# A change to a kernel

A Trainium2 kernel in Tile. Each change is traced through the code before it is run; then its result is given, and at the end why.

## The inputs

From the reference program:

~~~python
D_MODEL = 2048
BATCH = 1
SEQ = 256
DEPTH = 1
DEC_BATCH = 8
DEC_SEQ = 8
PAST_LEN = 2048
PAGE_SIZE = 128
N_META = 16
EPS = 1e-6
SSD_INNER = D_MODEL
SSD_HEADDIM = 64
SSD_HEADS = SSD_INNER // SSD_HEADDIM
SSD_GROUPS = 4
SSD_STATE = 128
SSD_CONV = 4
SSD_CHUNK = 128
SSD_CONV_DIM = SSD_INNER + 2 * SSD_GROUPS * SSD_STATE
POOL_WIDTH = D_MODEL
POOL_WINDOWS = (2, 4, 8, 16)
POOL_GROUPS = 4
POOL_GROUP_WIDTH = POOL_WIDTH // POOL_GROUPS
POOL_MAX = 16
N_BRANCH = 2
OFF_Z_SSD = 0
OFF_XBC = OFF_Z_SSD + SSD_INNER
OFF_DT = OFF_XBC + SSD_CONV_DIM
OFF_Z_POOL = OFF_DT + SSD_HEADS
OFF_U_POOL = OFF_Z_POOL + POOL_WIDTH
OFF_GATES = OFF_U_POOL + POOL_WIDTH
D_IN_PROJ = OFF_GATES + N_BRANCH * D_MODEL
kernel_name = "hybrid_ssd_pool_gated_decode_step"
_first_inputs = setup_inputs
_narrow_inputs = setup_inputs
~~~

The reference program's inputs, by name, type and shape:

~~~text
x_prompt: float32 [1, 256, 2048]
x_sample: float32 [8, 8, 2048]
state_conv: float32 [1, 8, 3, 3072]
state_ssm: float32 [1, 8, 32, 64, 128]
state_pool: float32 [1, 8, 15, 2048]
meta_tokens: float32 [16, 2048]
norm_w: float32 [1, 2048]
w_in: float32 [1, 2048, 13344]
conv_w: float32 [1, 4, 3072]
conv_b: float32 [1, 3072]
dt_bias: float32 [1, 32]
a_log: float32 [1, 32]
d_skip: float32 [1, 32]
ssd_norm_w: float32 [1, 2048]
w_proj_ssd: float32 [1, 2048, 2048]
pool_mix_w: float32 [1, 4, 512, 512]
pool_mix_b: float32 [1, 4, 512]
pool_scale: float32 [1, 2048]
w_proj_pool: float32 [1, 2048, 2048]
w_out: float32 [1, 2048, 2048]
final_norm_w: float32 [2048]
~~~

## The kernel

This version passes the check below. Parts that the changes do not touch are left out, as marked.

~~~python
from contextlib import ExitStack
import concourse.bass as bass
import concourse.tile as tile
from concourse import mybir
F32 = mybir.dt.float32
F32R = mybir.dt.float32r
AF = mybir.ActivationFunctionType
ALU = mybir.AluOpType
PSUM = bass.MemoryType.PSUM
DRAM = bass.MemoryType.DRAM
D = 2048
NMETA, SEQ, NSEQ, DEC = 16, 256, 8, 8
NP_, NS = NMETA + SEQ, NSEQ * DEC
T = NP_ + NS
TV = SEQ + NS
KT = 16
G, HPG, HD, NST = 4, 8, 64, 128
NH = G * HPG
EPS = 1e-6
RAWW = 3 + NP_ + NSEQ * (3 + DEC)
ACCW = RAWW - 3
UW = NP_ + NSEQ * (15 + DEC)
HW = 1024
TOK = ((0, 128), (128, 128), (256, 80))
CBC = ((0, 16, 272), (256, 128, 272), (400, 256, 336))
CBW = 480
CB2 = 400
NU0 = 8
NACC, NTR = 3, 3
SSD_AT, SSD_STEP = 52, 24
ULO = (14, 12, 8, 0)
_PC = {}
# ... lines 33 to 38 left out
def _units():
# ... lines 40 to 46 left out
    us = lambda g: [("u", 4 * g + i) for i in range(4)]
# ... lines 48 to 53 left out
def hybrid_step(tc, ctx, io):
    nc = tc.nc
    V, S, PE, GP, SY = nc.vector, nc.scalar, nc.tensor, nc.gpsimd, nc.sync
    cp = ctx.enter_context(tc.tile_pool(name="const", bufs=1))
    wp = ctx.enter_context(tc.tile_pool(name="wp", bufs=4))
    sp = ctx.enter_context(tc.tile_pool(name="slots", bufs=1))
    tp = ctx.enter_context(tc.tile_pool(name="tp", bufs=2))
    ps = ctx.enter_context(tc.tile_pool(name="ps", bufs=2, space=PSUM))
# ... lines 62 to 70 left out
    extra = {}
    def pool_of(tag):
        return sp if tag[0] == "s" else extra["p"]
    def drop(*names):
        for n in names:
            free_slots.append(live.pop(n))
# ... lines 77 to 80 left out
    ones = cp.tile([128, 128], F32, name="ones")
    cmask = cp.tile([128, CBW], F32, name="cmask")
    umask = cp.tile([96, 4], F32, name="umask")
    ddU = cp.tile([96, 2, NH], F32, name="ddU")
    sconv = cv.tile([128, 24, 24], F32, name="sconv", bufs=1)
    dtt = cp.tile([128, 3, NH], F32, name="dtt")
    act_ = cp.tile([128, 3, NH], F32, name="acum")
    dend = cp.tile([128, 3, NH], F32, name="dend")
    pbs = cp.tile([128, 16], F32, name="pbs")
    def pc(name, i):
        o, _ = _PC[name]
        return par[:, o + i:o + i + 1]
    sched = {}
    now = [0]
    def at(q, f):
        assert q >= now[0]
        sched.setdefault(q, []).append(f)
    def later(d, f):
        at(now[0] + d, f)
    def tick(q):
        now[0] = q
        for f in sched.pop(q, ()):
            f()
        now[0] = q + 1
    raws = {}
    def load_w(i, h):
        t = wp.tile([128, HW], F32, tag="raw", name=f"raw{i}_{h}")
# ... lines 108 to 129 stand in the diff
    nload = [0]
    def load_to(n):
        while nload[0] < min(n, len(halves)):
            load_w(*halves[nload[0]])
            nload[0] += 1
    start = ExitStack()
    s0 = start.enter_context(tc.tile_pool(name="start", bufs=1))
    wdt = s0.tile([128, KT, NH], F32, name="wdt")
    xg = [slot(f"x{q}", [128, 4, T]) for q in range(4)]
    sq = [slot(f"sq{q}", [128, 4, T]) for q in range(4)]
    wh = [s0.tile([128, 4, T], F32R, name=f"wh{q}") for q in range(4)]
    wl = [s0.tile([128, 4, T], F32R, name=f"wl{q}") for q in range(4)]
    SY.dma_start(out=xg[0], in_=io["xT"][:, 0:4, :])
    S.dma_start(out=par, in_=io["par"])
    S.dma_start(out=wdt, in_=io["wdt"])
# ... lines 145 to 150 left out
    V.tensor_tensor(out=wdt, in0=wdt, in1=par[:, o:o + 16].unsqueeze(2).to_broadcast([128, KT, NH]), op=ALU.mult)
    def half_k(acc, w, kk, bh, bl, n, first, last):
        hi, lo = w
# ... lines 154 to 158 left out
    acc0 = ps.tile([128, 512], F32, tag="acc", name="acc0", bufs=NACC)
    for q in range(4):
# ... lines 161 to 170 left out
        for k in range(4 * q, 4 * q + 4):
            half_k(acc0, whl[0, q // 2], k % 8, wh[q][:, k % 4, :], wl[q][:, k % 4, :], T, k == 0, k == 15)
        if q == 1:
            GP.tensor_tensor(out=sq[0], in0=sq[0], in1=sq[1], op=ALU.add)
        if q > 0:
            r = sq[q if q > 1 else 0]
            GP.tensor_tensor(out=r[:, 0:2, :], in0=r[:, 0:2, :], in1=r[:, 2:4, :], op=ALU.add)
            GP.tensor_tensor(out=r[:, 0, :], in0=r[:, 0, :], in1=r[:, 1, :], op=ALU.add)
    GP.dma_start(out=sconv, in_=io["sconv"])
    GP.dma_start(out=ident, in_=io["ident"])
    GP.dma_start(out=cmask, in_=io["cmask"])
    GP.dma_start(out=umask, in_=io["umask"])
    rstd = tp.tile([128, T], F32, tag="rstd", name="rstd", bufs=1)
    draw = s0.tile([128, T], F32, name="draw")
    drawT = cp.tile([128, 3, NH], F32, name="drawT")
    def rstd_make():
# ... lines 187 to 193 stand in the diff
            xh.append(slot(f"xh{q}", [128, 4, T], F32R))
            xl.append(slot(f"xl{q}", [128, 4, T], F32R))
    def draw_turn():
        pt = ps.tile([128, 512], F32, tag="tr", name="ps_dt", bufs=NTR)
        for i, (t0, n) in enumerate(TOK):
            PE.transpose(pt[:n, 128 * i:128 * i + 128], draw[:, t0:t0 + n], ident)
        V.memset(drawT, 0.0)
        for i, (t0, n) in enumerate(TOK):
            V.tensor_reduce(out=drawT[:n, i, :], in_=pt[:n, 128 * i:128 * i + 128].rearrange("p (c h) -> p h c", c=4),
                            axis=mybir.AxisListType.X, op=ALU.add)
    xh, xl = [], []
    def xnorm(k):
        q, c = divmod(k, 4)
        x = xg[q][:, c, :]
        V.scalar_tensor_tensor(out=x, in0=x, scalar=pc("norm_w", k), in1=rstd, op0=ALU.mult, op1=ALU.mult)
        def low():
            GP.tensor_tensor(out=xl[q][:, c, :], in0=x, in1=xh[q][:, c, :].bitcast(F32), op=ALU.subtract)
            if c == 3:
                drop(f"x{q}")
# ... lines 213 to 216 left out
    xs = {}
    prompt = lambda a: a[:, 0:NP_]
    def conv(c, acc, dst, raw=False):
# ... lines 220 to 222 left out
        GP.tensor_copy(out=rs[:, :, 0:3], in_=sconv[:, c, :].rearrange("p (b j) -> p b j", b=NSEQ))
# ... lines 224 to 227 left out
        else:
            S.activation(r[:, 3:3 + NP_], acc[:, 0:NP_], AF.Copy)
            S.activation(rs[:, :, 3:], v(acc), AF.Copy)
        GP.dma_start(out=io["oconv"][c], in_=r[:, NP_:RAWW])
        a = cv.tile([128, ACCW], F32, tag="cacc", name=f"cacc{c}")
        def first():
            S.activation(a, r[:, 0:ACCW], AF.Identity, bias=pc("conv_b", c), scale=pc("conv_w", 4 * c))
        def taps():
            for k in range(1, 4):
                V.scalar_tensor_tensor(out=a, in0=r[:, k:k + ACCW], scalar=pc("conv_w", 4 * c + k), in1=a,
                                       op0=ALU.mult, op1=ALU.add)
        def silu():
            S.activation(dst[:, 0:NP_], a[:, 0:NP_], AF.Silu)
            S.activation(dst[:, NP_:T].rearrange("p (b j) -> p b j", b=NSEQ), samp(a), AF.Silu)
        if raw:
            later(1, first)
# ... lines 244 to 250 stand in the diff
    def dt_chain():
        pm = slot("pm", [128, 3, T])
        sm = slot("sm", [128, 3, T])
        GP.dma_start(out=pm, in_=io["pmask"])
        GP.dma_start(out=sm, in_=io["smask"])
        wk = slot("dtw", [128, 4, T])
        dT = wk[0:32, 0, :]
        dd, ddT, ddR = wk[:, 1, 0:32], wk[0:32, 1, 32:112], wk[0:32, 1, 128:320]
        wk2 = wk[:, 2:4, :].rearrange("p a b -> p (a b)").rearrange("p (n c h) -> p n c h", c=3, h=NH)
        x, e, z, z2, q, dA, ea = (wk2[:, n] for n in range(7))
# ... lines 261 to 263 left out
        V.tensor_tensor(out=x, in0=drawT, in1=bias.unsqueeze(1).to_broadcast([128, 3, NH]), op=ALU.add)
        V.scalar_tensor_tensor(out=e, in0=x, scalar=-1.0, in1=x, op0=ALU.mult, op1=ALU.max)
        S.activation(e, e, AF.Exp, scale=-1.0)
        V.tensor_scalar(out=z, in0=e, scalar1=2.0, scalar2=None, op0=ALU.add)
        V.reciprocal(out=z, in_=z)
        V.tensor_tensor(out=z, in0=z, in1=e, op=ALU.mult)
        V.tensor_tensor(out=z2, in0=z, in1=z, op=ALU.mult)
        V.tensor_scalar(out=q, in0=z2, scalar1=2.0 / 15, scalar2=2.0 / 13, op0=ALU.mult, op1=ALU.add)
        for k in (11, 9, 7, 5, 3, 1):
            V.tensor_tensor(out=q, in0=q, in1=z2, op=ALU.mult)
            V.tensor_scalar(out=q, in0=q, scalar1=2.0 / k, scalar2=None, op0=ALU.add)
        V.tensor_tensor(out=q, in0=q, in1=z, op=ALU.mult)
        V.scalar_tensor_tensor(out=dtt, in0=x, scalar=0.0, in1=q, op0=ALU.max, op1=ALU.add)
        o, w = _PC["a_log"]
        S.activation(ea, par[:, o:o + w], AF.Exp)
        for i in range(3):
            V.scalar_tensor_tensor(out=dA[:, i, :], in0=dtt[:, i, :], scalar=-1.0, in1=ea, op0=ALU.mult, op1=ALU.mult)
        def pe():
            pt2 = ps.tile([128, 512], F32, tag="tr", name="ps_cum", bufs=NTR)
            pq = ps.tile([128, 512], F32, tag="tr", name="ps_cumT", bufs=NTR)
            for j, mk in enumerate((pm, sm)):
                for i, (t0, n) in enumerate(TOK):
                    for s, (s0, sn) in enumerate(TOK):
                        PE.matmul(pt2[:n, 96 * j + 32 * i:96 * j + 32 * i + 32], lhsT=mk[:sn, s, t0:t0 + n],
# ... lines 288 to 310 stand in the diff
    ssd = {}
    ydone = set()
    def ssd_stages_of(g):
        sd = ssd["p"]
        Bg, Cg = Bs[:, g, :], Cs[:, g, :]
        st = {}
        h0 = g * HPG
        def bc_load(hf):
            b = sd.tile([128, 4, T], F32, tag="bc", name=f"bc{g}_{hf}", bufs=1)
            GP.dma_start(out=b, in_=acT[h0 + 4 * hf:h0 + 4 * hf + 4, :].partition_broadcast(128))
            st["bc", hf] = b
        def hin_load(q):
            t = sd.tile([128, 2, 512], F32, tag="hin", name=f"hin{g}_{q}", bufs=4)
            SY.dma_start(out=t, in_=io["ssmT"][2 * q:2 * q + 2, :, 512 * g:512 * g + 512].rearrange("b n f -> n b f"))
            st["hin", q] = t
        def s_load():
            bc_load(0)
        def s_cb():
            p = ps.tile([128, 512], F32, tag="tr", name=f"ps_cb{g}", bufs=NTR)
# ... lines 330 to 349 stand in the diff
            for c in range(4):
                GP.tensor_copy(out=r[:, c], in_=rep3(xs[g][:, c, NP_:T]))
            st["rep"] = r.rearrange("p c a r t -> p c a (r t)")
        def s_bu():
            pb = ps.tile([128, 512], F32, tag="tr", name=f"ps_bu{g}", bufs=NTR)
            for hb in range(2):
# ... lines 356 to 368 stand in the diff
                t0, n = TOK[i]
# ... lines 370 to 390 stand in the diff
                m = sd.tile([128, 2, CBW], F32, tag="M", name=f"M{g}_{pr}", bufs=3)
                b = st["bc", pr // 2]
                for e in range(2):
                    hh = 2 * pr + e
                    for i, (t0, n) in enumerate(TOK):
                        o, lo, hi = CBC[i]
# ... lines 397 to 418 stand in the diff
                x = v8(st["xdt"][:n, i, :])
                GP.tensor_tensor(out=x, in0=x, in1=dend[:n, i, h0:h0 + HPG].unsqueeze(2).to_broadcast([n, HPG, HD]), op=ALU.mult)
        def s_pstate():
            p = ps.tile([128, 512], F32, tag="st", name=f"ps_st{g}")
# ... lines 423 to 430 stand in the diff
                m = st["M", c]
                for i, (t0, n) in enumerate(TOK):
                    o, a, b = CBC[i]
                    for e in range(2):
                        hh = 2 * c + e
# ... lines 436 to 443 stand in the diff
                p = ps.tile([128, 512], F32, tag="st", name=f"ps_yo{g}_{hb}")
                for j in range(4):
                    b = 4 * hb + j
                    PE.matmul(p[32 * j:32 * j + 32, :], lhsT=Cg[:, NP_ + 32 * hb:NP_ + 32 * hb + 32],
# ... lines 448 to 454 stand in the diff
            def f():
                p = ps.tile([128, 512], F32, tag="tr", name=f"ps_yt{g}_{hb}", bufs=NTR)
# ... lines 457 to 471 stand in the diff
            E = st["E"][:, :, DEC * b + DEC - 1:DEC * b + DEC].to_broadcast([128, HPG, HD])
            GP.tensor_tensor(out=hv, in0=hv, in1=E, op=ALU.mult)
        def s_new(b):
            def f():
# ... lines 476 to 495 stand in the diff
    def z_evac(m, acc):
        g, c = divmod(m, 4)
        assert g in ydone
# ... lines 499 to 529 stand in the diff
        u = extra["t"].tile([128, UW], F32, tag="u", name=f"u{m}")
        us = u[:, NP_:].rearrange("p (b j) -> p b j", b=NSEQ)
        GP.dma_start(out=us[:, :, 0:15], in_=io["spool"][m].rearrange("p (b j) -> p b j", b=NSEQ))
        lo = ULO[g]
# ... lines 534 to 558 stand in the diff
            pool["z", g] = slot(f"zp{g}", [128, 4, TV])
        S.activation(pool["z", g][:, c, :], acc[:, 0:TV], AF.Silu)
    ph, pl_ = {}, {}
    def mix_evac(g, c, acc):
        m = 4 * g + c
# ... lines 564 to 576 stand in the diff
        S.activation(t, acc[:, 0:TV], AF.Sigmoid)
        gates[m] = t
    def br_evac(m, acc):
        q, c = divmod(m, 4)
        if c == 0:
            m1[q] = slot(f"m1{q}", [128, 4, TV])
        V.tensor_tensor(out=m1[q][:, c, :], in0=acc[:, 0:TV], in1=gates.pop(m), op=ALU.mult)
    def gp_evac(m, acc):
        q, c = divmod(m, 4)
        if c == 0:
            gpv[q] = slot(f"gp{q}", [128, 4, TV])
        S.activation(gpv[q][:, c, :], acc[:, 0:TV], AF.Sigmoid)
    def bp_evac(m, acc):
        q, c = divmod(m, 4)
        if c == 0:
            mh[q] = slot(f"mh{q}", [128, 4, TV], F32R)
            ml[q] = slot(f"ml{q}", [128, 4, TV], F32R)
# ... lines 594 to 601 stand in the diff
    fin = {}
    def wo_evac(m, acc):
# ... lines 604 to 620 stand in the diff
            fin["ps"] = [ps.tile([128, 512], F32, tag="tr", name=f"ps_fin{i}", bufs=NTR) for i in range(3)]
        for i, (t0, n) in enumerate(VT):
            PE.matmul(fin["ps"][i][:n, 0:1], lhsT=fin[which][:, t0:t0 + n], rhs=ones[:, 0:1], start=first, stop=not first)
    def xoper(k, full):
        a = slice(0, T) if full else slice(NMETA, T)
        return xh[k // 4][:, k % 4, a], xl[k // 4][:, k % 4, a]
    def oper(hs, ls, k):
        return hs[k // 4][:, k % 4, :], ls[k // 4][:, k % 4, :]
    def quarter_mm(i, qq, acc, kind, idx):
        w = whl[i, qq // 2]
        n = TV
        for kk in range(4 * (qq % 2), 4 * (qq % 2) + 4):
            if kind == "mix":
# ... lines 634 to 643 left out
            else:
                lo = {"B": 0, "C": 0, "xs": 0, "u": ULO[idx // 4]}.get(kind, NMETA)
# ... lines 646 to 649 left out
        if qq % 2:
            whl.pop((i, qq // 2))
    V.tensor_tensor(out=pbs, in0=par[:, _PC["pool_mix_b"][0]:_PC["pool_mix_b"][0] + 16],
                    in1=par[:, _PC["pool_scale"][0]:_PC["pool_scale"][0] + 16], op=ALU.mult)
    def evac(i, kind, idx, acc):
        if kind == "B":
            conv(16 + idx, acc, Bs[:, idx, :], i < NU0)
        elif kind == "C":
            conv(20 + idx, acc, Cs[:, idx, :], i < NU0)
        elif kind == "xs":
            if idx % 4 == 0:
                xs[idx // 4] = slot(f"xs{idx // 4}", [128, 4, T])
            conv(idx, acc, xs[idx // 4][:, idx % 4, :])
# ... lines 663 to 681 stand in the diff
        free_slots.extend(f"x{j}" for j in range(10))
        extra["t"] = ctx.enter_context(tc.tile_pool(name="tp2", bufs=2))
# ... lines 684 to 690 stand in the diff
        if i == NU0:
            start.close()
            ssd["p"] = scope.enter_context(tc.tile_pool(name="ssd", bufs=1))
            for g in range(G):
                for d, f in ssd_stages_of(g):
                    at(SSD_AT + SSD_STEP * g + d, f)
        if (kind, idx) == ("gs", 0):
            late()
        if (kind, idx) == ("u", 0):
            drop(*[n for q in range(4) for n in (f"yh{q}", f"yl{q}")])
        if (kind, idx) == ("bp", 0):
            drop(*[n for q in range(4) for n in (f"xh{q}", f"xl{q}")])
        if (kind, idx) == ("wo", 0):
            drop(*[n for q in range(4) for n in (f"ph{q}", f"pl{q}")])
            for q in range(4):
                hn[q] = slot(f"hn{q}", [128, 4, TV])
# ... lines 707 to 731 stand in the diff
    for i, (t0, n) in enumerate(VT):
        V.tensor_scalar(out=v[:n, i:i + 1], in0=fin["ps"][i][:n, 0:1], scalar1=1.0 / D, scalar2=EPS, op0=ALU.mult, op1=ALU.add)
    S.activation(t, v, AF.Sqrt)
    V.reciprocal(out=r, in_=t)
    V.tensor_tensor(out=t, in0=r, in1=r, op=ALU.mult)
    V.scalar_tensor_tensor(out=t, in0=t, scalar=-0.5, in1=v, op0=ALU.mult, op1=ALU.mult)
    V.scalar_tensor_tensor(out=r, in0=t, scalar=1.5, in1=r, op0=ALU.add, op1=ALU.mult)
    dg = tp.tile([128, 3, 128], F32, tag="dg", name="dg", bufs=1)
    p = ps.tile([128, 512], F32, tag="st", name="ps_r")
    for i, (t0, n) in enumerate(VT):
        V.tensor_scalar(out=dg[:n, i, :n], in0=ident[:n, :n], scalar1=r[:n, i:i + 1], scalar2=None, op0=ALU.mult)
        PE.matmul(p[:, t0:t0 + n], lhsT=ones[:n, :], rhs=dg[:n, i, :n], start=True, stop=True)
    rb = tp.tile([128, TV], F32, tag="t2", name="rb")
    S.activation(rb, p[:, :TV], AF.Copy)
# ... lines 746 to 750 left out
def _masks():
# ... lines 752 to 757 left out
    pm = np.where(same & (a <= t), 1.0, 0.0)
    cen = np.where((t >= mid) & (a > mid) & (a <= t), 1.0, 0.0) - np.where((t < mid) & (a > t) & (a <= mid), 1.0, 0.0)
    pm = np.where((seg[:, None] < 0) & (seg[None, :] < 0), cen, pm)
    sm = np.where(same & (a > t), 1.0, 0.0)
# ... lines 762 to 764 left out
        for i, (t0, n) in enumerate(TOK):
# ... lines 766 to 768 left out
    for i, (t0, n) in enumerate(TOK):
        o, lo, hi = CBC[i]
# ... lines 771 to 773 left out
def kernel(**inputs):
# ... lines 775 to 788 left out
        "zp": tiles(w_in[:, 5152:7200]), "u": tiles(w_in[:, 7200:9248]), "gs": tiles(w_in[:, 9248:11296]),
        "gp": tiles(w_in[:, 11296:13344]), "br": tiles(a["w_proj_ssd"][0]), "bp": tiles(a["w_proj_pool"][0]),
        "wo": tiles(a["w_out"][0]),
# ... lines 792 to 808 left out
    pm, sm, cm, um = _masks()
# ... lines 810 to 815 left out
    io = {k: nc.dram_tensor(k, v.shape, F32, kind="ExternalInput").ap() for k, v in ins.items()}
    io.update({k: nc.dram_tensor(k, v, F32, kind="ExternalOutput").ap() for k, v in outs.items()})
# ... lines 818 to 834 left out
~~~

## The check

Each version is built for the chip and then run in the instruction-level simulator with its race detector on. The run must end, and the outputs must be finite and agree with the reference within bounds. A version can fail by a data race, a semaphore race, a deadlock, NaN or inf, wrong values, a read of memory that it has not written, or a refusal by the build. The simulator fills memory that was never written with NaN and refuses most reads of bytes that still belong to an earlier tile. Tile gives a tile its slot at its first write; tiles of one tag take their slots in the order in which the code first writes them, while other ready work may be reordered; a deadlock over slots is found when the kernel is built. The race detector takes semaphore waits and drains, with what follows from them, as order. Queue order serves between TensorE's matmuls and transposes, except in the row-tile case below; on another engine it does not order a compute instruction's write after an earlier compute instruction's read, whatever the distance. It also counts as data races, when nothing orders them, two engines on one PSUM bank and 32-partition quadrant, reads included; two matmuls from different row tiles of one tiling mode into one bank and quadrant; and two Pool instructions in which different Q7 cores both read or both write the same 16 partitions, the cores being counted from each operand's start partition. A wait on an engine's compute instruction covers its earlier compute instructions. Most reads of SBUF or PSUM bytes last written under another tensor's name are refused, padding included.

## Change 1, to the kernel above

~~~diff
--- before.py
+++ after.py
@@ -108,22 +108,31 @@
         SY.dma_start(out=t, in_=io["wall"][i, h])
         raws[i, h] = t
     whl = {}
-    def prep(i, h):
-        r = raws.pop((i, h))
+    def prep_hi(i, h):
+        r = raws[i, h]
         hi = wp.tile([128, HW], F32R, tag="hi", name=f"hi{i}_{h}")
+        S.activation(hi, r, AF.Copy)
+        whl[i, h] = hi
+    def prep_lo(i, h):
+        r, hi = raws.pop((i, h)), whl[i, h]
         lo = wp.tile([128, HW], F32R, tag="lo", name=f"lo{i}_{h}")
-        S.activation(hi, r, AF.Copy)
         V.tensor_tensor(out=lo, in0=r, in1=hi.bitcast(F32), op=ALU.subtract)
         whl[i, h] = (hi, lo)
+    def prep(i, h):
+        prep_hi(i, h)
+        prep_lo(i, h)
     def rsqrt(out, ss, n, name):
-        v = tp.tile([128, n], F32, tag="nv", bufs=1, name=f"nv{name}")
-        t = tp.tile([128, n], F32, tag="nt", bufs=1, name=f"nt{name}")
-        V.tensor_scalar(out=v, in0=ss, scalar1=n_scale[name[0]], scalar2=EPS, op0=ALU.mult, op1=ALU.add)
-        S.activation(t, v, AF.Sqrt)
-        V.reciprocal(out=out, in_=t)
-        V.tensor_tensor(out=t, in0=out, in1=out, op=ALU.mult)
-        V.scalar_tensor_tensor(out=t, in0=t, scalar=-0.5, in1=v, op0=ALU.mult, op1=ALU.mult)
-        V.scalar_tensor_tensor(out=out, in0=t, scalar=1.5, in1=out, op0=ALU.add, op1=ALU.mult)
+        v = tp.tile([128, n], F32, tag="nv", name=f"nv{name}", bufs=1)
+        t = tp.tile([128, n], F32, tag="nt", name=f"nt{name}", bufs=1)
+        def f1():
+            V.tensor_scalar(out=v, in0=ss, scalar1=n_scale[name[0]], scalar2=EPS, op0=ALU.mult, op1=ALU.add)
+            S.activation(t, v, AF.Sqrt)
+        def f2():
+            V.reciprocal(out=out, in_=t)
+            V.tensor_tensor(out=t, in0=out, in1=out, op=ALU.mult)
+            V.scalar_tensor_tensor(out=t, in0=t, scalar=-0.5, in1=v, op0=ALU.mult, op1=ALU.mult)
+            V.scalar_tensor_tensor(out=out, in0=t, scalar=1.5, in1=out, op0=ALU.add, op1=ALU.mult)
+        return f1, f2
     n_scale = {"i": 1.0 / D, "g": 1.0 / 512, "f": 1.0 / D}
     NU = len(UNITS)
     halves = [(i, h) for i in range(NU) for h in range(2)]
@@ -187,7 +196,8 @@
         pst = ps.tile([128, 512], F32, tag="st", name="ps_rms")
         for q in (0, 2, 3):
             PE.matmul(pst[:, :T], lhsT=ones, rhs=sq[q][:, 0, :], start=(q == 0), stop=(q == 3))
-        rsqrt(rstd, pst[:, :T], T, "i")
+        for f in rsqrt(rstd, pst[:, :T], T, "i"):
+            f()
         V.tensor_tensor(out=draw, in0=psd[:, :T], in1=rstd, op=ALU.mult)
         drop("sq0", "sq1", "sq2", "sq3")
         for q in range(4):
@@ -244,7 +254,7 @@
         else:
             first()
         later(2 if raw else 1, taps)
-        later(4 if raw else 3, silu)
+        later(3 if raw else 2, silu)
     def samp(a):
         return bass.AP(a.tensor, a.offset + NP_ + 3, [a.ap[0], [11, NSEQ], [1, DEC]])
     acT = dr.tile([NH, T], F32, name="acT")
@@ -288,23 +298,27 @@
                                   rhs=dA[:sn, s, :], start=(s == 0), stop=(s == 2))
             for s, (s0, sn) in enumerate(TOK):
                 PE.matmul(pq[:32, :T], lhsT=dA[:sn, s, :], rhs=pm[:sn, s, :], start=(s == 0), stop=(s == 2))
-            V.tensor_copy(out=dT, in_=pq[:32, :T])
-            GP.dma_start(out=acT, in_=dT)
-            for i, (t0, n) in enumerate(TOK):
-                V.tensor_copy(out=act_[:n, i, :], in_=pt2[:n, 32 * i:32 * i + 32])
-                S.activation(dend[:n, i, :], pt2[:n, 96 + 32 * i:128 + 32 * i], AF.Exp)
-            V.tensor_tensor(out=dd[:80], in0=dtt[:80, 2, :], in1=dend[:80, 2, :], op=ALU.mult)
+            def post():
+                V.tensor_copy(out=dT, in_=pq[:32, :T])
+                for i, (t0, n) in enumerate(TOK):
+                    V.tensor_copy(out=act_[:n, i, :], in_=pt2[:n, 32 * i:32 * i + 32])
+                    S.activation(dend[:n, i, :], pt2[:n, 96 + 32 * i:128 + 32 * i], AF.Exp)
+            later(1, post)
+            later(2, lambda: GP.dma_start(out=acT, in_=dT))
+            later(3, lambda: V.tensor_tensor(out=dd[:80], in0=dtt[:80, 2, :], in1=dend[:80, 2, :], op=ALU.mult))
         def pe2():
             p = ps.tile([128, 512], F32, tag="tr", name="ps_dd", bufs=NTR)
             PE.transpose(p[:32, 0:80], dd[:80], ident[:80, :80])
-            V.tensor_copy(out=ddT, in_=p[:32, 0:80])
-            GP.tensor_copy(out=ddR.rearrange("p (a r t) -> p a r t", a=2, r=3), in_=rep3(ddT[:, 16:80]))
+            later(1, lambda: V.tensor_copy(out=ddT, in_=p[:32, 0:80]))
+            later(2, lambda: GP.tensor_copy(out=ddR.rearrange("p (a r t) -> p a r t", a=2, r=3), in_=rep3(ddT[:, 16:80])))
         def pe3():
             p = ps.tile([128, 512], F32, tag="tr", name="ps_ddU", bufs=NTR)
             for hb in range(2):
                 PE.transpose(p[:96, 32 * hb:32 * hb + 32], ddR[:, 96 * hb:96 * hb + 96], ident[:32, :32])
-            V.tensor_copy(out=ddU, in_=p[:96, 0:64].rearrange("p (a h) -> p a h", a=2))
-            drop("pm", "sm", "dtw")
+            def post():
+                V.tensor_copy(out=ddU, in_=p[:96, 0:64].rearrange("p (a h) -> p a h", a=2))
+                drop("pm", "sm", "dtw")
+            later(1, post)
         return pe, pe2, pe3
     def rep3(a):
         return bass.AP(a.tensor, a.offset, [a.ap[0], [32, 2], [0, 3], [1, 32]])
@@ -330,20 +344,24 @@
             for i, (t0, n) in enumerate(TOK):
                 o, a, b = CBC[i]
                 PE.matmul(p[:n, o:o + b - a], lhsT=Bg[:, t0:t0 + n], rhs=Cg[:, a:b], start=True, stop=True)
-            cb = sd.tile([128, CBW], F32, tag="cb", name=f"cb{g}", bufs=1)
-            V.tensor_tensor(out=cb[:, 0:CB2], in0=p[:, 0:CB2], in1=cmask[:, 0:CB2], op=ALU.mult)
-            V.tensor_tensor(out=cb[:80, CB2:CBW], in0=p[:80, CB2:CBW], in1=cmask[:80, CB2:CBW], op=ALU.mult)
-            st["cb"] = cb
+            def post():
+                cb = sd.tile([128, CBW], F32, tag="cb", name=f"cb{g}", bufs=1)
+                V.tensor_tensor(out=cb[:, 0:CB2], in0=p[:, 0:CB2], in1=cmask[:, 0:CB2], op=ALU.mult)
+                V.tensor_tensor(out=cb[:80, CB2:CBW], in0=p[:80, CB2:CBW], in1=cmask[:80, CB2:CBW], op=ALU.mult)
+                st["cb"] = cb
+            later(1, post)
             st["xdt"] = sd.tile([128, 3, 512], F32, tag="xdt", name=f"xdt{g}", bufs=1)
             st["E"] = sd.tile([128, HPG, NS], F32, tag="E", name=f"E{g}", bufs=1)
         def s_bt():
             pb = ps.tile([128, 512], F32, tag="tr", name=f"ps_bt{g}", bufs=NTR)
             for i, (t0, n) in enumerate(((0, 128), (128, 128), (256, 16))):
                 PE.transpose(pb[:n, 128 * i:128 * i + 128], Bg[:, t0:t0 + n], ident)
-            bt = sd.tile([128, 3, 128], F32, tag="bt", name=f"bt{g}", bufs=1)
-            S.activation(bt[:, 0:2, :], pb[:, 0:256].rearrange("p (a b) -> p a b", a=2), AF.Copy)
-            S.activation(bt[:16, 2, :], pb[:16, 256:384], AF.Copy)
-            st["bt"] = bt
+            def post():
+                bt = sd.tile([128, 3, 128], F32, tag="bt", name=f"bt{g}", bufs=1)
+                S.activation(bt[:, 0:2, :], pb[:, 0:256].rearrange("p (a b) -> p a b", a=2), AF.Copy)
+                S.activation(bt[:16, 2, :], pb[:16, 256:384], AF.Copy)
+                st["bt"] = bt
+            later(1, post)
         def s_rep():
             r = sd.tile([128, 5, 2, 3, 32], F32, tag="M", name=f"rep{g}", bufs=3)
             GP.tensor_copy(out=r[:, 4], in_=rep3(Bg[:, NP_:T]))
@@ -356,13 +374,15 @@
                 PE.transpose(pb[:96, 128 * hb:128 * hb + 128], st["rep"][:, 4, hb, :], ident)
             br = sd.tile([96, 2, 128], F32R, tag="br", name=f"br{g}", bufs=1)
             pv = pb[:96, 0:256].rearrange("p (a b) -> p a b", a=2)
-            S.activation(br, pv, AF.Copy)
-            V.tensor_tensor(out=br[32:64], in0=pv[32:64], in1=br[32:64].bitcast(F32), op=ALU.subtract)
-            for hb in range(2):
-                bm = sd.tile([96, 4, 128], F32R, tag=f"bm{hb}", name=f"bm{g}_{hb}", bufs=1)
-                GP.tensor_tensor(out=bm, in0=br[:, hb:hb + 1, :].bitcast(F32).to_broadcast([96, 4, 128]),
-                                in1=umask.unsqueeze(2).to_broadcast([96, 4, 128]), op=ALU.mult)
-                st["bm", hb] = bm
+            def mask():
+                for hb in range(2):
+                    bm = sd.tile([96, 4, 128], F32R, tag=f"bm{hb}", name=f"bm{g}_{hb}", bufs=1)
+                    GP.tensor_tensor(out=bm, in0=br[:, hb:hb + 1, :].bitcast(F32).to_broadcast([96, 4, 128]),
+                                     in1=umask.unsqueeze(2).to_broadcast([96, 4, 128]), op=ALU.mult)
+                    st["bm", hb] = bm
+            later(1, lambda: S.activation(br, pv, AF.Copy))
+            later(2, lambda: V.tensor_tensor(out=br[32:64], in0=pv[32:64], in1=br[32:64].bitcast(F32), op=ALU.subtract))
+            later(3, mask)
         v8 = lambda a: a.rearrange("p (h d) -> p h d", h=HPG)
         def s_tr(i):
             def f():
@@ -370,21 +390,24 @@
                 p = ps.tile([128, 512], F32, tag="tr", name=f"ps_xt{g}_{i}", bufs=NTR)
                 for c in range(4):
                     PE.transpose(p[:n, 128 * c:128 * c + 128], xs[g][:, c, t0:t0 + n], ident)
-                V.tensor_tensor(out=v8(st["xdt"][:n, i, :]), in0=v8(p[:n, :]),
-                                in1=dtt[:n, i, h0:h0 + HPG].unsqueeze(2).to_broadcast([n, HPG, HD]), op=ALU.mult)
+                later(1, lambda: V.tensor_tensor(
+                    out=v8(st["xdt"][:n, i, :]), in0=v8(p[:n, :]),
+                    in1=dtt[:n, i, h0:h0 + HPG].unsqueeze(2).to_broadcast([n, HPG, HD]), op=ALU.mult))
             return f
         def s_tu(hb):
             def f():
                 p = ps.tile([128, 512], F32, tag="tr", name=f"ps_xu{g}_{hb}", bufs=NTR)
                 for c in range(4):
                     PE.transpose(p[:96, 128 * c:128 * c + 128], st["rep"][:, c, hb, :], ident)
-                t = sd.tile([128, 512], F32, tag="xu", name=f"xu{g}_{hb}", bufs=1)
-                V.tensor_tensor(out=v8(t[:96]), in0=v8(p[:96, :]),
-                                in1=ddU[:, hb, h0:h0 + HPG].unsqueeze(2).to_broadcast([96, HPG, HD]), op=ALU.mult)
-                r = sd.tile([96, 512], F32R, tag=f"xr{hb}", name=f"xr{g}_{hb}", bufs=1)
-                S.activation(r, t[:96], AF.Copy)
-                later(1, lambda: V.tensor_tensor(out=r[64:96], in0=t[64:96], in1=r[64:96].bitcast(F32), op=ALU.subtract))
-                st["xr", hb] = r
+                def post():
+                    t = sd.tile([128, 512], F32, tag="xu", name=f"xu{g}_{hb}", bufs=1)
+                    V.tensor_tensor(out=v8(t[:96]), in0=v8(p[:96, :]),
+                                    in1=ddU[:, hb, h0:h0 + HPG].unsqueeze(2).to_broadcast([96, HPG, HD]), op=ALU.mult)
+                    r = sd.tile([96, 512], F32R, tag=f"xr{hb}", name=f"xr{g}_{hb}", bufs=1)
+                    later(1, lambda: S.activation(r, t[:96], AF.Copy))
+                    later(2, lambda: V.tensor_tensor(out=r[64:96], in0=t[64:96], in1=r[64:96].bitcast(F32), op=ALU.subtract))
+                    st["xr", hb] = r
+                later(1, post)
             return f
         def s_dec(pr):
             def f():
@@ -397,22 +420,23 @@
                         V.tensor_scalar(out=m[:n, e, o:o + hi - lo], in0=b[:n, hh % 4, lo:hi],
                                         scalar1=act_[:n, i, h0 + hh:h0 + hh + 1], scalar2=0.0,
                                         op0=ALU.subtract, op1=ALU.min)
-                S.activation(m[:, :, 0:CB2], m[:, :, 0:CB2], AF.Exp)
-                S.activation(m[:80, :, CB2:CBW], m[:80, :, CB2:CBW], AF.Exp)
-                if pr % 2:
-                    hf = pr // 2
-                    S.activation(st["E"][:, 4 * hf:4 * hf + 4, :], b[:, :, NP_:T], AF.Exp)
+                def exps():
+                    S.activation(m[:, :, 0:CB2], m[:, :, 0:CB2], AF.Exp)
+                    S.activation(m[:80, :, CB2:CBW], m[:80, :, CB2:CBW], AF.Exp)
+                    if pr % 2:
+                        hf = pr // 2
+                        S.activation(st["E"][:, 4 * hf:4 * hf + 4, :], b[:, :, NP_:T], AF.Exp)
+                    if pr == 1:
+                        later(1, lambda: bc_load(1))
+                def times():
+                    cb = st["cb"]
+                    V.tensor_tensor(out=m[:, :, 0:CB2], in0=m[:, :, 0:CB2],
+                                    in1=cb[:, 0:CB2].unsqueeze(1).to_broadcast([128, 2, CB2]), op=ALU.mult)
+                    V.tensor_tensor(out=m[:80, :, CB2:CBW], in0=m[:80, :, CB2:CBW],
+                                    in1=cb[:80, CB2:CBW].unsqueeze(1).to_broadcast([80, 2, 80]), op=ALU.mult)
                 st["M", pr] = m
-                if pr == 1:
-                    bc_load(1)
-            return f
-        def s_dec2(pr):
-            def f():
-                m, cb = st["M", pr], st["cb"]
-                V.tensor_tensor(out=m[:, :, 0:CB2], in0=m[:, :, 0:CB2],
-                                in1=cb[:, 0:CB2].unsqueeze(1).to_broadcast([128, 2, CB2]), op=ALU.mult)
-                V.tensor_tensor(out=m[:80, :, CB2:CBW], in0=m[:80, :, CB2:CBW],
-                                in1=cb[:80, CB2:CBW].unsqueeze(1).to_broadcast([80, 2, 80]), op=ALU.mult)
+                later(1, exps)
+                later(2, times)
             return f
         def s_xde():
             for i, n in ((0, 128), (1, 128), (2, 16)):
@@ -423,8 +447,8 @@
             for i, n in ((0, 128), (1, 128), (2, 16)):
                 PE.matmul(p, lhsT=st["bt"][:n, i, :], rhs=st["xdt"][:n, i, :], start=(i == 0), stop=(i == 2))
             o = sd.tile([128, 512], F32, tag="xu", name=f"so{g}", bufs=1)
-            S.activation(o, p, AF.Copy)
-            GP.dma_start(out=io["ossmp"][:, 512 * g:512 * g + 512], in_=o)
+            later(1, lambda: S.activation(o, p, AF.Copy))
+            later(2, lambda: GP.dma_start(out=io["ossmp"][:, 512 * g:512 * g + 512], in_=o))
         def s_y(c):
             def f():
                 p = ps.tile([128, 512], F32, tag="tr", name=f"ps_y{g}_{c}", bufs=NTR)
@@ -436,8 +460,8 @@
                         PE.matmul(p[64 * e:64 * e + 64, a:b], lhsT=st["xdt"][:n, i, 64 * hh:64 * hh + 64],
                                   rhs=m[:n, e, o:o + b - a], start=(i == 0), stop=(i == 2), skip_group_check=True)
                 y = xs[g][:, c, NMETA:T]
-                V.scalar_tensor_tensor(out=y, in0=y, scalar=pc("d_skip", 4 * g + c), in1=p[:, NMETA:T],
-                                       op0=ALU.mult, op1=ALU.add)
+                later(1, lambda: V.scalar_tensor_tensor(out=y, in0=y, scalar=pc("d_skip", 4 * g + c), in1=p[:, NMETA:T],
+                                                        op0=ALU.mult, op1=ALU.add))
             return f
         def s_yoff1(hb):
             def f():
@@ -448,7 +472,7 @@
                               rhs=st["hin", b // 2][:, b % 2, :], start=True, stop=True, skip_group_check=True,
                               tile_position=(0, 32 * j))
                 o = sd.tile([128, 512], F32, tag="yo", name=f"yo{g}_{hb}", bufs=2)
-                S.activation(o, p, AF.Copy)
+                later(1, lambda: S.activation(o, p, AF.Copy))
                 st["yo", hb] = o
             return f
         def s_yoff2(hb):
@@ -457,15 +481,19 @@
                 o = st["yo", hb]
                 for c in range(4):
                     PE.transpose(p[:, 128 * c:128 * c + 128], o[:, 128 * c:128 * c + 128], ident)
-                t = sd.tile([128, 4, 4, DEC], F32, tag="yof", name=f"yof{g}_{hb}", bufs=1)
-                for e in range(2):
-                    r = slice(64 * e, 64 * e + 64)
-                    pa = p[r, :]
-                    src = bass.AP(pa.tensor, pa.offset, [pa.ap[0], [128, 4], [40, 4], [1, DEC]])
-                    E = st["E"][r].rearrange("p (c e) t -> p c e t", e=2)[:, :, e, 32 * hb:32 * hb + 32]
-                    V.tensor_tensor(out=t[r], in0=src, in1=E.rearrange("p c (j t) -> p c j t", j=4), op=ALU.mult)
-                y = xs[g][:, :, NP_ + 32 * hb:NP_ + 32 * hb + 32]
-                V.tensor_tensor(out=y, in0=y, in1=t.rearrange("p c j t -> p c (j t)"), op=ALU.add)
+                def post():
+                    t = sd.tile([128, 4, 4, DEC], F32, tag="yof", name=f"yof{g}_{hb}", bufs=1)
+                    for e in range(2):
+                        r = slice(64 * e, 64 * e + 64)
+                        pa = p[r, :]
+                        src = bass.AP(pa.tensor, pa.offset, [pa.ap[0], [128, 4], [40, 4], [1, DEC]])
+                        E = st["E"][r].rearrange("p (c e) t -> p c e t", e=2)[:, :, e, 32 * hb:32 * hb + 32]
+                        V.tensor_tensor(out=t[r], in0=src, in1=E.rearrange("p c (j t) -> p c j t", j=4), op=ALU.mult)
+                    y = xs[g][:, :, NP_ + 32 * hb:NP_ + 32 * hb + 32]
+                    V.tensor_tensor(out=y, in0=y, in1=t.rearrange("p c j t -> p c (j t)"), op=ALU.add)
+                    if hb == 1:
+                        ydone.add(g)
+                later(1, post)
             return f
         def s_hdec(b):
             hv = v8(st["hin", b // 2][:, b % 2, :])
@@ -476,20 +504,19 @@
                 p = ps.tile([128, 512], F32, tag="st", name=f"ps_hn{g}_{b}")
                 PE.matmul(p, lhsT=st["bm", b // 4][:, b % 4, :], rhs=st["xr", b // 4], start=True, stop=True)
                 h = st["hin", b // 2][:, b % 2, :]
-                V.tensor_tensor(out=h, in0=h, in1=p, op=ALU.add)
+                later(1, lambda: V.tensor_tensor(out=h, in0=h, in1=p, op=ALU.add))
             return f
         def s_store(q):
             GP.dma_start(out=io["ossms"][2 * q:2 * q + 2, :, 512 * g:512 * g + 512].rearrange("b n f -> n b f"),
                          in_=st["hin", q])
         plan = [(0, s_load), (0, s_rep), (0, s_cb), (1, s_bt), (2, s_tr(0)), (3, s_tr(1)), (4, s_tr(2)), (3, s_dec(0)),
-                (4, s_dec2(0)), (4, s_bu), (5, s_dec(1)), (5, s_tu(0)), (6, s_dec2(1)), (7, s_tu(1)), (7, s_yoff1(0)),
-                (7, s_y(0)), (9, s_yoff1(1)), (9, s_dec(2)), (10, s_dec2(2)), (10, s_y(1)),
-                (12, s_dec(3)), (13, s_dec2(3)), (14, s_y(2)), (16, s_y(3)), (17, s_xde), (18, s_yoff2(0)),
-                (19, s_yoff2(1)), (19, lambda: ydone.add(g)), (20, s_pstate)]
-        plan += [(3 + q // 2, lambda q=q: hin_load(q)) for q in range(4)]
-        plan += [(13 + b // 2, lambda b=b: s_hdec(b)) for b in range(8)]
-        plan += [(17 + b, s_new(b)) for b in range(8)]
-        plan += [(20 + 2 * q, lambda q=q: s_store(q)) for q in range(4)]
+                (5, s_dec(1)), (5, s_bu), (6, s_tu(0)), (9, s_tu(1)), (8, s_yoff1(0)), (10, s_yoff1(1)), (8, s_y(0)),
+                (10, s_y(1)), (10, s_dec(2)), (13, s_dec(3)), (14, s_y(2)), (17, s_y(3)), (19, s_xde), (18, s_yoff2(0)),
+                (19, s_yoff2(1)), (21, s_pstate)]
+        plan += [(3 + q // 2 + q // 2, lambda q=q: hin_load(q)) for q in range(4)]
+        plan += [(15 + b // 2, lambda b=b: s_hdec(b)) for b in range(8)]
+        plan += [(16 + b, s_new(b)) for b in range(8)]
+        plan += [(19 + 2 * q, lambda q=q: s_store(q)) for q in range(4)]
         return sorted(plan, key=lambda p: p[0])
     gn = {}
     yh, yl = [], []
@@ -499,31 +526,39 @@
         sz = tp.tile([128, TV], F32, tag="t1", name=f"sz{m}")
         S.activation(sz, acc[:, 0:TV], AF.Silu)
         y = xs[g][:, c, NMETA:T]
-        V.tensor_tensor(out=y, in0=y, in1=sz, op=ALU.mult)
+        later(1, lambda: V.tensor_tensor(out=y, in0=y, in1=sz, op=ALU.mult))
         if c == 0:
-            gn["ss"] = tp.tile([128, TV], F32, tag="ss", name=f"ss{g}")
-            later(1, lambda: S.activation(gn["ss"], y, AF.Square))
+            gn[g] = tp.tile([128, TV], F32, tag="ss", name=f"ss{g}")
+            later(2, lambda: S.activation(gn[g], y, AF.Square))
         else:
-            sq = tp.tile([128, TV], F32, tag="t2", name=f"sqy{m}")
-            later(1, lambda: S.activation(sq, y, AF.Square))
-            later(2, lambda: GP.tensor_tensor(out=gn["ss"], in0=gn["ss"], in1=sq, op=ALU.add))
+            def square():
+                sq = tp.tile([128, TV], F32, tag="t2", name=f"sqy{m}")
+                S.activation(sq, y, AF.Square)
+                later(1, lambda: GP.tensor_tensor(out=gn[g], in0=gn[g], in1=sq, op=ALU.add))
+            later(2, square)
     def norm_group(g):
         p = ps.tile([128, 512], F32, tag="st", name=f"ps_gn{g}")
-        PE.matmul(p[:, :TV], lhsT=ones, rhs=gn["ss"], start=True, stop=True)
-        r = tp.tile([128, TV], F32, tag="t2", name=f"rg{g}")
-        rsqrt(r, p[:, :TV], TV, f"g{g}")
-        for c in range(4):
-            y = xs[g][:, c, NMETA:T]
-            V.scalar_tensor_tensor(out=y, in0=y, scalar=pc("ssd_norm_w", 4 * g + c), in1=r, op0=ALU.mult, op1=ALU.mult)
+        PE.matmul(p[:, :TV], lhsT=ones, rhs=gn[g], start=True, stop=True)
+        def scale():
+            for c in range(4):
+                y = xs[g][:, c, NMETA:T]
+                V.scalar_tensor_tensor(out=y, in0=y, scalar=pc("ssd_norm_w", 4 * g + c), in1=r, op0=ALU.mult, op1=ALU.mult)
+        r = tp.tile([128, TV], F32, tag="rstd", name=f"rg{g}", bufs=1)
+        f1, f2 = rsqrt(r, p[:, :TV], TV, f"g{g}")
+        later(1, f1)
+        later(2, f2)
+        later(3, scale)
     def y_split(g):
         h = slot(f"yh{g}", [128, 4, TV], F32R)
         l = slot(f"yl{g}", [128, 4, TV], F32R)
         y = xs[g][:, :, NMETA:T]
         S.activation(h, y, AF.Copy)
-        V.tensor_tensor(out=l, in0=y, in1=h.bitcast(F32), op=ALU.subtract)
         yh.append(h)
         yl.append(l)
-        drop(f"xs{g}")
+        def low():
+            V.tensor_tensor(out=l, in0=y, in1=h.bitcast(F32), op=ALU.subtract)
+            drop(f"xs{g}")
+        later(1, low)
     pool = {}
     def u_evac(m, acc):
         g, c = divmod(m, 4)
@@ -534,25 +569,27 @@
         S.activation(u[:, lo:NP_], acc[:, 0:NP_ - lo], AF.Copy)
         S.activation(us[:, :, 15:], acc[:, NP_ - lo:T - lo].rearrange("p (b j) -> p b j", b=NSEQ), AF.Copy)
         GP.dma_start(out=io["opool"][m], in_=u[:, 256:UW])
-        s = u
-        for lv in range(g + 1):
-            n = extra["t"].tile([128, UW], F32, tag=f"ps{lv % 2}", name=f"ps{m}_{lv}", bufs=1)
-            d = 1 << lv
-            V.tensor_tensor(out=n[:, lo + d:UW], in0=s[:, lo + d:UW], in1=s[:, lo:UW - d], op=ALU.add)
-            s, lo = n, lo + d
-        pl = tp.tile([128, TV], F32, tag="t1", name=f"pl{m}")
-        w = 1.0 / (2 << g)
-        V.scalar_tensor_tensor(out=pl[:, 0:SEQ], in0=s[:, NMETA:NP_], scalar=w, in1=u[:, NMETA:NP_],
-                               op0=ALU.mult, op1=ALU.subtract)
-        V.scalar_tensor_tensor(out=pl[:, SEQ:].rearrange("p (b j) -> p b j", b=NSEQ),
-                               in0=s[:, NP_:].rearrange("p (b j) -> p b j", b=NSEQ)[:, :, 15:], scalar=w,
-                               in1=us[:, :, 15:], op0=ALU.mult, op1=ALU.subtract)
         if c == 0:
             pool["ph", g] = slot(f"pmh{g}", [128, 4, TV], F32R)
             pool["pl", g] = slot(f"pml{g}", [128, 4, TV], F32R)
         h, l = pool["ph", g][:, c, :], pool["pl", g][:, c, :]
-        S.activation(h, pl, AF.Copy)
-        later(1, lambda: V.tensor_tensor(out=l, in0=pl, in1=h.bitcast(F32), op=ALU.subtract))
+        def means():
+            s, lo = u, ULO[g]
+            for lv in range(g + 1):
+                n = extra["t"].tile([128, UW], F32, tag=f"ps{lv % 2}", name=f"ps{m}_{lv}", bufs=1)
+                d = 1 << lv
+                V.tensor_tensor(out=n[:, lo + d:UW], in0=s[:, lo + d:UW], in1=s[:, lo:UW - d], op=ALU.add)
+                s, lo = n, lo + d
+            pl = tp.tile([128, TV], F32, tag="t1", name=f"pl{m}")
+            w = 1.0 / (2 << g)
+            V.scalar_tensor_tensor(out=pl[:, 0:SEQ], in0=s[:, NMETA:NP_], scalar=w, in1=u[:, NMETA:NP_],
+                                   op0=ALU.mult, op1=ALU.subtract)
+            V.scalar_tensor_tensor(out=pl[:, SEQ:].rearrange("p (b j) -> p b j", b=NSEQ),
+                                   in0=s[:, NP_:].rearrange("p (b j) -> p b j", b=NSEQ)[:, :, 15:], scalar=w,
+                                   in1=us[:, :, 15:], op0=ALU.mult, op1=ALU.subtract)
+            later(1, lambda: S.activation(h, pl, AF.Copy))
+            later(2, lambda: V.tensor_tensor(out=l, in0=pl, in1=h.bitcast(F32), op=ALU.subtract))
+        later(1, means)
     def zp_evac(m, acc):
         g, c = divmod(m, 4)
         if c == 0:
@@ -564,13 +601,15 @@
         if c == 0:
             ph[g] = slot(f"ph{g}", [128, 4, TV], F32R)
             pl_[g] = slot(f"pl{g}", [128, 4, TV], F32R)
-        t = tp.tile([128, TV], F32, tag="t1", name=f"mx{m}")
+        t = extra["t"].tile([128, TV], F32, tag="gs", name=f"mx{m}", bufs=5)
         S.activation(t, acc[:, 0:TV], AF.Identity, bias=pbs[:, m:m + 1], scale=pc("pool_scale", m))
-        V.tensor_tensor(out=t, in0=t, in1=pool["z", g][:, c, :], op=ALU.mult)
-        S.activation(ph[g][:, c, :], t, AF.Copy)
-        V.tensor_tensor(out=pl_[g][:, c, :], in0=t, in1=ph[g][:, c, :].bitcast(F32), op=ALU.subtract)
-        if c == 3:
-            drop(f"zp{g}", f"pmh{g}", f"pml{g}")
+        later(1, lambda: V.tensor_tensor(out=t, in0=t, in1=pool["z", g][:, c, :], op=ALU.mult))
+        later(2, lambda: S.activation(ph[g][:, c, :], t, AF.Copy))
+        def low():
+            V.tensor_tensor(out=pl_[g][:, c, :], in0=t, in1=ph[g][:, c, :].bitcast(F32), op=ALU.subtract)
+            if c == 3:
+                drop(f"zp{g}", f"pmh{g}", f"pml{g}")
+        later(3, low)
     gates, m1, mh, ml, gpv = {}, {}, {}, {}, {}
     def gs_evac(m, acc):
         t = extra["t"].tile([128, TV], F32, tag="gs", name=f"gs{m}", bufs=5)
@@ -594,8 +633,8 @@
         t = tp.tile([128, TV], F32, tag="t1", name=f"bpt{m}")
         V.tensor_tensor(out=t, in0=acc[:, 0:TV], in1=gpv[q][:, c, :], op=ALU.mult)
         V.tensor_tensor(out=t, in0=t, in1=m1[q][:, c, :], op=ALU.add)
-        S.activation(mh[q][:, c, :], t, AF.Copy)
-        later(1, lambda: V.tensor_tensor(out=ml[q][:, c, :], in0=t, in1=mh[q][:, c, :].bitcast(F32), op=ALU.subtract))
+        later(1, lambda: S.activation(mh[q][:, c, :], t, AF.Copy))
+        later(2, lambda: V.tensor_tensor(out=ml[q][:, c, :], in0=t, in1=mh[q][:, c, :].bitcast(F32), op=ALU.subtract))
         if c == 3:
             drop(f"gp{q}", f"m1{q}")
     hn = {}
@@ -604,17 +643,21 @@
         q, c = divmod(m, 4)
         y = hn[q][:, c, :]
         V.tensor_tensor(out=y, in0=y, in1=acc[:, 0:TV], op=ALU.add)
-        if m == 0:
-            fin["ss"] = tp.tile([128, TV], F32, tag="ss", name="fss")
-            S.activation(fin["ss"], y, AF.Square)
+        def square():
+            if m == 0:
+                fin["ss"] = tp.tile([128, TV], F32, tag="ss", name="fss")
+                S.activation(fin["ss"], y, AF.Square)
+            else:
+                sq = tp.tile([128, TV], F32, tag="t2", name=f"fsq{m}")
+                S.activation(sq, y, AF.Square)
+                fin["sq"] = sq
+                if m < 15:
+                    later(1, lambda: V.tensor_tensor(out=fin["ss"], in0=fin["ss"], in1=sq, op=ALU.add))
+            S.activation(y, y, AF.Copy, scale=pc("final_w", m))
+        if m < 15:
+            later(1, square)
         else:
-            sq = tp.tile([128, TV], F32, tag="t2", name=f"fsq{m}")
-            S.activation(sq, y, AF.Square)
-            if m < 15:
-                V.tensor_tensor(out=fin["ss"], in0=fin["ss"], in1=sq, op=ALU.add)
-            else:
-                fin["sq"] = sq
-        S.activation(y, y, AF.Copy, scale=pc("final_w", m))
+            square()
     VT = ((0, 128), (128, 128), (256, 64))
     def fin_sum(which, first):
         if first:
@@ -663,19 +706,18 @@
         else:
             dict(z=z_evac, gs=gs_evac, br=br_evac, u=u_evac, zp=zp_evac, gp=gp_evac, bp=bp_evac, wo=wo_evac)[kind](idx, acc)
     at(7, rstd_make)
-    at(7, lambda: evac(0, "B", 0, acc0))
     at(11, draw_turn)
     for k in range(KT):
         at(8 + 5 * k // 4, lambda k=k: xnorm(k))
     dts = []
     at(4 * NU0 + 1, lambda: dts.extend(dt_chain()))
     for j in range(3):
-        at(4 * NU0 + 5 + 2 * j, lambda j=j: dts[j]())
+        at(4 * NU0 + (6, 11, 15)[j], lambda j=j: dts[j]())
     first = {}
     for i, (kind, idx) in enumerate(UNITS):
         first.setdefault((kind, idx), i)
     for g in range(G):
-        at(4 * first["z", 4 * g + 3] + 6, lambda g=g: norm_group(g))
+        at(4 * first["z", 4 * g + 3] + 10, lambda g=g: norm_group(g))
     def late():
         scope.close()
         extra["p"] = ctx.enter_context(tc.tile_pool(name="slots2", bufs=1))
@@ -684,7 +726,7 @@
         drop("Bs", "Cs")
         GP.dma_start(out=io["opold"], in_=io["spold"])
         for g in range(4):
-            at(4 * first["gs", 0] + 2 + g, lambda g=g: y_split(g))
+            at(4 * first["gs", 0] + 10 + g, lambda g=g: y_split(g))
     prep(*halves[2])
     load_to(7)
     for i, (kind, idx) in enumerate(UNITS):
@@ -707,25 +749,27 @@
                 GP.dma_start(out=hn[q], in_=io["xT"][:, 4 * q:4 * q + 4, NMETA:T])
         if kind == "mix":
             acc = [ps.tile([128, 512], F32, tag="tr" if c < 3 else "acc", name=f"acc{i}_{c}", bufs=3) for c in range(4)]
-        elif i:
-            acc = ps.tile([128, 512], F32, tag="acc", name=f"acc{i}", bufs=NACC)
+        else:
+            acc = acc0 if i == 0 else ps.tile([128, 512], F32, tag="acc", name=f"acc{i}", bufs=NACC)
         for qq in range(4):
             if qq % 2 == 0:
                 n = 2 * i + qq // 2 + 3
                 if n < len(halves):
-                    prep(*halves[n])
+                    prep_hi(*halves[n])
+            else:
+                if n < len(halves):
+                    prep_lo(*halves[n])
                 load_to(n + 5)
             if i:
                 quarter_mm(i, qq, acc, kind, idx)
             if kind == "mix":
-                mix_evac(idx, qq, acc[qq])
-            if qq == 3 and kind != "mix" and i > 1:
-                evac(i, kind, idx, acc)
+                at(4 * i + qq + 1, lambda g=idx, c=qq, a=acc: mix_evac(g, c, a[c]))
+            elif qq == 3 and (kind, idx) != ("wo", 15):
+                at(max(4 * i + 4, 8 + i), lambda i=i, k=kind, j=idx, a=acc: evac(i, k, j, a))
             tick(4 * i + qq)
-            if i == 1 and qq == 3:
-                evac(i, kind, idx, acc)
-            if (kind, idx, qq) == ("wo", 15, 1):
+            if (kind, idx, qq) == ("wo", 15, 2):
                 fin_sum("ss", True)
+    wo_evac(15, acc)
     fin_sum("sq", False)
     v, t, r = (tp.tile([128, 3], F32, tag=f"f{j}", name=f"fin{j}", bufs=1) for j in range(3))
     V.memset(v, 1.0)
~~~

### Trace

**Step 1. Hunks in order.**
- `prep` is split into `prep_hi` and `prep_lo` (tags hi, lo, raw). `rsqrt` returns `f1, f2` (nv, nt).
- `rstd_make` calls both at once. `conv` moves `silu` one tick earlier relative to its caller.
- dt chain: `post`, the acT store, `dd`, ddT, ddR and ddU are deferred.
- SSD stages: PSUM readers move behind `later`; `s_dec2` is folded into `s_dec`; `plan` is renumbered; `ydone` is set by the last `s_yoff2`.
- `z_evac`, `norm_group`, `y_split`: deferred; `gn[g]` is keyed by group; `rg` takes tag rstd.
- `u_evac`, `mix_evac`, `bp_evac`, `wo_evac`: deferred; `mx` takes tag gs.
- Main loop: evacuations run through `at(max(4*i+4, 8+i))`; start ticks for dt, norm and split move.

**Step 2. Weight halves.** For i=0, qq=0, n=3: `prep_hi` stores a bare hi in `whl`, and qq=1 replaces it with the pair. Does any matmul see the bare value? Unit i reads half 2i+qq//2, three behind n, so no. Raw has 4 buffers: after lo of half n, `load_to(n + 5)` adds half n+4 beside n+1 to n+3, and `raws.pop` has already read half n. Hi and lo of n reuse the slot of n-4, whose matmuls end with the preceding half. `n` at odd qq is still the loop's value, since `quarter_mm` has its own. Closed.

**Step 3. First evacuations.** `acc0` is evacuated at max(4,8)=8, unit 1 at 9, unit 2 at 12. `rstd_make` runs at 7, so rstd precedes both. Acc buffers: acc0, acc1, acc2; unit 3 first writes the fourth at tick 12, after acc0's evacuation at 8. In the middle, unit i is read in tick 4i+4 while unit i+1 fills another bank. Lines 220 to 222 of `conv` are left out.

**Step 4. conv timing.** A plain evacuation now has now=4i+4: first at once, taps 4i+5, silu 4i+6. Formerly it was called before tick 4i+3 with silu three later, also 4i+6. Raw, from unit 2 on: 4i+5, 4i+6, 4i+7. Silu therefore ends on the same ticks, and `s_rep` at 52+24g sees the same xs state.

**Step 5. dt chain.** `dt_chain` is at 33, pe 38, post 39, acT store 40, dd 41; pe2 43, ddT 44, ddR 45; pe3 47, ddU 48 and the drop there. The first `bc_load` is at 52 and `s_tu` at 58. Does the later drop starve `slot`? The xs1 group cannot evacuate before 52 if xs0 fills units 8 to 11; the unit list is left out, so that is not settled, but SSD_AT=52 fits it.

**Step 6. SSD group, offsets from 52+24g.**
- cb is written at 1; M0 is subtracted at 3, exp 4, times 5, read by `s_y(0)` at 8. M1: 5, 6, 7, read 10. M2: 10, 11, 12, read 14. M3: 13, 14, 15, read 17.
- M has three buffers: rep, M0, M1, then M2 takes M0's, whose last reader `s_y(0)` is at 8. M3 takes rep's, whose last reader `s_tu(1)` is at 9. The next rep takes M1, read at 10.
- bc has one buffer: E's first half is written from it in `exps` at 6, the second load is at 7, and `s_dec(2)` at 10 looks it up.
- xdt is written at 3, 4, 5; `s_xde` at 19 follows `s_y(3)` at 17; `s_pstate` is at 21.
- s_bu 5: br 6, subtract 7, masks 8. xr0: post 7, copy 8, subtract 9; xr1: 10, 11, 12. xu has one buffer: xu0 is last read at 9, xu1 written at 10, so at 22.

**Step 7. hin.** Loads at 3 and 5, `s_yoff1` at 8 and 10, decay at 15 to 18, `s_new(b)` at 16+b with its add at 17+b. Does a store overtake an add? q=0 stores at 19, adds at 17, 18; q=1 at 21, adds 19, 20; q=3 at 25, adds 23, 24. Each is after. The next group loads at 27.

**Step 8. PSUM slots.** Plan entries were queued earlier, so at tick 21 `s_pstate` and `s_new(5)` come before the read of hn4. With two st buffers, hn5 needs hn4's bank. Is that a cycle? By its data the add of hn4 into h depends on the hn4 matmul and the earlier decay only, not on hn5 or ps_st, whose own readers are emitted at 22. The V add can proceed and free the bank. The same holds for tr, where each reader depends only on its own transposes. No cycle.

**Step 9. `assert g in ydone`.** It is now set at 72+24g. The old code set it at 71+24g and evacuated before tick 4i+3, so the passing order needs 4i+2 ≥ 71+24g, hence i ≥ 18+6g. Now evacuation falls at 76+24g or later. Holds.

**Step 10. z, norm, split.** For z unit i: multiply 4i+5, square 4i+6, GP add 4i+7, norm at 4i+10, f1, f2, scale to 4i+13. `rg` in tag rstd has one buffer; the prior rstd is last used near tick 32. If z15 directly precedes gs0, scale(3) is at +9 from gs0; split(0) at +10, split(3) at +13, its low at +14. A br unit three after gs0 reads yh[3] at +15, so it is covered; a nearer br would not be, and the unit order is unseen. Five gs buffers suggest several gs units ahead of br.

**Step 11. Pool path.** u unit i: means 4i+5, h 4i+6, l 4i+7. The old l came at 4i+4, so mix could not follow directly; from unit i+2 it is called after tick 4i+7. `means` sets its own `s, lo`, so no unbound name. mx uses four of five gs buffers; gates are gone through `gates.pop(m)`, since u0 drops yh after br. Its drop of zp, pmh, pml comes at 4i+7, before the next unit's evacuation at 4i+8, so slots balance as before.

**Step 12. Tail.** bp15: mh 4i+5, ml 4i+6; wo0 reads k 12 to 15 at qq=3, issued after tick 4i+6. Just in time. wo14: add at 4j, square 4j+1, ss add 4j+2 with j the last unit; `fin_sum("ss", True)` comes after tick 4j+2. wo15 calls `square()` directly, which sets fin["sq"] before the final sum. No `later` work is left pending there.

**Step 13. Legality and space.** Moved instructions keep their operands, engines and partitions. GP still touches no PSUM, as the Trainium skill's PSUM page demands. TensorE and its readers meet in a bank only through tile dependencies. Tags shrink or stay, so space does not grow.

**Step 14. Weighing.** No fault was found in the printed lines. The riskiest new access is wo0's read of ml[3] one tick after its write, closed by `later(2, ...)` landing at 4i+6. What remains open is the unseen unit order around br and bp. The forecast is a pass.

Verdict before the run: it passes the check (chance of passing: 82 in 100).

### Result

The version passed the check.

## Why change 1 passed

A near version read memory that it had not written, or went out of bounds:

~~~text
RuntimeError: Attempt to read data for sbuf tensor rstd_245 (id: 42) accessed memory that's uninitialized
~~~

From that version to this one:

~~~diff
--- before.py
+++ after.py
@@ -766,5 +766,5 @@
                 at(4 * i + qq + 1, lambda g=idx, c=qq, a=acc: mix_evac(g, c, a[c]))
             elif qq == 3 and (kind, idx) != ("wo", 15):
-                at(4 * i + 4 + (i < 2), lambda i=i, k=kind, j=idx, a=acc: evac(i, k, j, a))
+                at(max(4 * i + 4, 8 + i), lambda i=i, k=kind, j=idx, a=acc: evac(i, k, j, a))
             tick(4 * i + qq)
             if (kind, idx, qq) == ("wo", 15, 2):
~~~

The tightest place is unit 0's evacuation, because `rstd` has to be written first. `rstd_make` is queued by `at(7, rstd_make)`. The old kernel queued `evac(0, "B", 0, acc0)` behind it on that same tick, and change 1 deletes that line.

The order now rests on `at(max(4 * i + 4, 8 + i), ...)`, which gives 8 for unit 0, 9 for unit 1 and 12 for unit 2. The near version's `4 * i + 4 + (i < 2)` gives 5, 9 and 12, so only unit 0 differs. At tick 5 its `conv` is emitted before `rstd_make`.

A read emitted before the write has no writer to depend on, and the message reports exactly `rstd_245` as uninitialized. The reading instruction is likely the raw branch of `conv`; its lines are left out and the message does not name it. Among the printed users, `draw` follows the write inside `rstd_make`, and `xnorm` starts at 8.

The deciding rule is the check's ban on reading unwritten memory, together with the code's tick order. The delay costs no bank: unit 3 is the first to need acc0's buffer, at tick 12.

On a chip. No chip run of this version is shown, and a pass in the simulator leaves that open.

The trace in hindsight. The forecast was right. Step 3 decided it: evacuations at 8, 9 and 12 against `rstd_make` at 7, and unit 3's first write at 12. No step's conclusion is found false. Step 8's reason for the tr ring is stated too narrowly: `ps_cb` and `ps_y` in that tag are filled by matmuls, and readers there also need `cmask`, `dtt`, `ddU` or `E`.

Step 14 ranks wo0's read of `ml` as riskiest. That read is indeed ordered, but the near run broke at the place step 3 had closed.

Steps 3, 5 and 10 touched left-out lines: the start of `conv`, and the unit order. Step 10's "Five gs buffers suggest several gs units ahead of br" was a guess. The pass settles, for the simulator, the doubts about slots in step 5, the st ring in step 8 and the distance from `y_split` to br.

To carry over. When evacuations move from direct calls to a tick schedule, compute the first units' ticks by hand and compare them with the tick that emits the write of each shared operand. A general formula can place unit 0 ahead of a one-time setup step.
